# A change to a kernel

A Trainium2 kernel in raw Bass. Each change is traced through the code before it is run; then its result is given, and at the end why.

## The inputs

From the reference program:

~~~python
D_MODEL = 1024
BATCH = 1
SEQ = 1024
DEPTH = 2
DEC_BATCH = 8
DEC_SEQ = 4
PAST_LEN = 8192
PAGE_SIZE = 128
N_EVEN = (DEPTH + 1) // 2
N_ODD = DEPTH // 2
GLA_HEADS = 4
GLA_V_WIDTH = D_MODEL // 2
GLA_DV = GLA_V_WIDTH // GLA_HEADS
GLA_DK = GLA_DV // 2
GLA_K_WIDTH = GLA_HEADS * GLA_DK
GLA_RANK = 16
GLA_TAU = 16.0
GLA_CHUNK = 16
S5_WIDTH = D_MODEL - GLA_V_WIDTH
S5_GROUP = 16
S5_GROUPS = S5_WIDTH // S5_GROUP
S5_STATE = 64
LRU_WIDTH = D_MODEL
LRU_BLOCKS = 8
LRU_BLOCK = LRU_WIDTH // LRU_BLOCKS
LRU_C = 8.0
CONV_WIDTH = 4
D_FF = 4 * D_MODEL
NORM_EPS = 1e-6
EVEN_IN_WIDTH = 2 * GLA_K_WIDTH + 2 * GLA_V_WIDTH + GLA_RANK + S5_WIDTH
kernel_name = 'hybrid_gla_s5_rglru_step'
~~~

The reference program's inputs, by name, type and shape:

~~~text
x_prompt: float32 [1, 1024, 1024]
x_sample: float32 [8, 4, 1024]
state_gla: float32 [1, 8, 4, 64, 128]
state_s5_re: float32 [1, 8, 32, 64]
state_s5_im: float32 [1, 8, 32, 64]
state_lru: float32 [1, 8, 1024]
state_conv: float32 [1, 8, 3, 1024]
norm_mix_even: float32 [1, 1024]
w_in_even: float32 [1, 1024, 2064]
gla_w_a2: float32 [1, 16, 256]
gla_b_a2: float32 [1, 256]
gla_norm: float32 [1, 512]
s5_a_re: float32 [1, 32, 64]
s5_a_im: float32 [1, 32, 64]
s5_log_dt: float32 [1, 32]
s5_b_re: float32 [1, 32, 64, 16]
s5_b_im: float32 [1, 32, 64, 16]
s5_c_re: float32 [1, 32, 16, 64]
s5_c_im: float32 [1, 32, 16, 64]
s5_d: float32 [1, 32, 16]
s5_w_glu: float32 [1, 512, 512]
s5_b_glu: float32 [1, 512]
w_out_even: float32 [1, 1024, 1024]
norm_mix_odd: float32 [1, 1024]
w_in_odd: float32 [1, 1024, 2048]
conv_w: float32 [1, 4, 1024]
conv_b: float32 [1, 1024]
lru_w_r: float32 [1, 8, 128, 128]
lru_b_r: float32 [1, 1024]
lru_w_i: float32 [1, 8, 128, 128]
lru_b_i: float32 [1, 1024]
lru_lam: float32 [1, 1024]
w_out_odd: float32 [1, 1024, 1024]
norm_mlp: float32 [2, 1024]
w_up: float32 [2, 1024, 4096]
w_down: float32 [2, 4096, 1024]
norm_final: float32 [1024]
~~~

## The kernel

This version passes the check below. Parts that the changes do not touch are left out, as marked.

~~~python
from contextlib import ExitStack
import concourse.bass as bass
from concourse import mybir
F32 = mybir.dt.float32
F32R = mybir.dt.float32r
ALU = mybir.AluOpType
ACT = mybir.ActivationFunctionType
P = 128
D = 1024
KT = D // P
SEQ = 1024
NB, NS = 8, 4
T = SEQ + NB * NS
# ... lines 14 to 33 left out
       "count": (360, 488)}
NCST = 488
class Chain:
    def __init__(self, eng, sem):
        self.eng, self.sem, self.n, self.var, self.per = eng, sem, 0, None, 0
    def run(self, ins):
        self.n += 1
        return ins.then_inc(self.sem, 1)
    def value(self):
        return self.n if self.var is None else self.var * self.per + self.n
    def wait(self):
        self.eng.wait_ge(self.sem, self.value())
    def link(self, ins):
        self.run(ins)
        self.wait()
    def loop(self, var, per):
        self.var, self.per, self.first = var, per, self.n
    def end(self, trips):
        assert self.n - self.first == self.per, (self.n - self.first, self.per)
        self.var, self.n = None, self.first + self.per * trips
def index(names):
    return {name: n for n, name in enumerate(names)}
HG = FT // 2
ODD_W = ["xb0", "xb1", "xb2"]
for _n in range(1, KT):
    ODD_W += [f"gate{_n - 1}"] + ([f"xb{_n + 2}"] if _n + 2 < KT else [])
ODD_W.append(f"gate{KT - 1}")
STREAM = index(["u0", "u1", "u2", "u3", "q0", "g0", "q1", "k0", "g1", "k1", "g2", "g3", "alr",
                "v0", "v1", "v2", "v3", "glu0", "glu1"] + [f"ez{j}" for j in range(KT // 2)]
               + [f"eo{j}" for j in range(KT // 2)]
               + ODD_W
               + [f"outo{m}" for m in range(KT)])
NT = len(STREAM)
RAW, SLOTS = 2, 4
POOL_LOADS = 27
ORDER = (6, 7, 4, 5, 2, 3, 0, 1)
UNITS = KT * 3
_odd = ["xb0", "xb1"]
for _n in range(KT):
    if _n < KT - 1:
        _odd += [f"r{_n}", f"gate{_n - 1}" if _n else "xb2", f"i{_n}"] + ([f"xb{_n + 2}"] if 0 < _n < KT - 2 else [])
_odd += [f"gate{KT - 2}", f"r{KT - 1}", f"i{KT - 1}", f"gate{KT - 1}"]
ACC = index(["u0", "u1", "u2", "norm0", "u3", "q0", "g0", "q1", "k0", "g1", "k1", "g2", "g3", "alr",
             "lg0", "v0", "lg1", "v2", "v1", "glu0", "glu1", "glu2", "glu3",
             "head0", "head1", "head2", "head3"] + [f"oute{m}" for m in range(KT)]
            + _odd + [f"outo{m}" for m in range(KT)])
S5R = index(["ab0t", "ab0r", "cd0a", "cd0b", "ab1t", "ab1r", "cd1a", "cd1b", "ef0a", "ef0b", "ab2t", "ab2r",
             "cd2a", "cd2b", "ef1a", "ef1b", "ab3t", "ab3r", "cd3a", "cd3b", "ef2a", "ef2b", "ef3a", "ef3b"])
XW, XB = 528, 264
UNIT = 512
RING_AT = (3584, 0, 3072)
F0, F1 = 1, 0
A11, S1, S2, S4, S3, A12, A22 = range(7)
D_S1, D_S4, D_A11, D_S2, D_S3, D_A22, D_A12 = range(7)
D_BLOCK = ((1, 1), (0, 1), (0, 0), (0, 1), (1, 1), (1, 0), (0, 0))
# ... lines 89 to 95 stand in the diff
LAST_MARK = UP_MARKS + TURN_MARKS * TURNS + UP_MARKS + DOWN_MARKS
LAST_EV = UP_EVS + TURN_EVS * TURNS + UP_EVS + KT
LAST_UNIT = UP_UNITS + TURN_UNITS * TURNS + UP_UNITS + DOWN_UNITS
W_SUMS, H_SUMS = 8, 6
H_COUNT = PAIR_UNITS * TURNS + 4
TURN_SQS, TURN_RELUS = 6, 4
SQ_COUNT, RELU_COUNT = TURN_SQS * TURNS + 4, TURN_RELUS * TURNS + 2
X_PARTS = 28
X_ORDER = (ORDER, tuple(range(KT)))
X_ROWS = ((4, 5, 6, 7, 2, 3, 0, 1), tuple(range(KT)))
PARTS_REST = [(name, i) for i in range(4) for name in ("t2", "b22")] + [(name, i) for name in ("t3", "b21", "n4") for i in range(4)]
PARTS = ([(name, i) for i in range(4) for name in ("b11", "t1")] + PARTS_REST,
         [("b11", 0), ("t1", 0), ("b11", 1), ("t1", 1), ("b11", 2), ("b11", 3), ("t1", 2), ("t1", 3)] + PARTS_REST)
X_COUNT = tuple({part: n + 1 for n, part in enumerate(parts)} for parts in PARTS)
X_SLOT = {part: n for n, part in enumerate(
    [("t1", 2), ("t1", 3)] + [(name, i) for i in range(4) for name in ("t2", "b22")]
    + [("b21", i) for i in range(4)] + [("n4", 0), ("n4", 1)])}
SPLIT = {}
_at = 0
for _name, _n in (("norm0", KT), ("z", 4), ("zg", 4), ("o", 4), ("norm2", KT), ("mix", 8)):
    SPLIT[_name] = _at
    _at += _n
SSQ_N = KT - 1
NSUM = ((0, 0, 512), (1, 512, 1024), (0, 1024, T))
L = 8
NC = SEQ // L
PQ = 4
GQ = 8
NG = 4
CW = NC + 2 * NB
YW = NC + NB
GC = 128
NGC = SEQ // GC
BL = 16
NBL = GC // BL
LR = 96
MAGIC = 1.5 * 2.0 ** 23
CUT12 = 1.5 * 2.0 ** 13
TWO_PI_1, TWO_PI_2 = 6.28125, 0.0019353071795864769
def trunk_kernel(nc, x_t, w_stream, w_mlp, par_d, par5_d, cst_d, w_a2, w_ri, st_gla, odd_lru, odd_conv,
                 y_t, s5_out, lru_out, conv_out, gla_p, gla_s):
    u_scr = nc.dram_tensor("u_scratch", (NG, P, L, CW), F32, kind="Internal").ap()
    y_scr = nc.dram_tensor("y_scratch", (NG, P, GQ, YW), F32, kind="Internal").ap()
    t_scr = nc.dram_tensor("t_scratch", (NG, (2 * L - 1) * 16, P), F32, kind="Internal").ap()
    z_scr = nc.dram_tensor("z_scratch", (NG, P, T), F32, kind="Internal").ap()
    g_scr = nc.dram_tensor("g_scratch", (NG, P, T), F32, kind="Internal").ap()
    xz_scr = nc.dram_tensor("xz_scratch", (KT, P, T), F32, kind="Internal").ap()
    with ExitStack() as ctx:
        def sem(name):
            return ctx.enter_context(nc.semaphore(name))
        def sb(stack, name, shape, dt=F32):
            return stack.enter_context(nc.sbuf_tensor(name, shape, dt))
        with ExitStack() as spare:
            QM1 = sb(spare, "QM1", [P, 2 * T])
            QI1 = sb(spare, "QI1", [P, 2 * SEQ])
# ... lines 151 to 163 left out
        with ExitStack() as spare:
            TH = sb(spare, "TH", [P, 2, T], F32R)
            TR = sb(spare, "TR", [P, 4, XW], F32R)
# ... lines 167 to 217 left out
                S = sb(gla, "S", [P, 2, P])
# ... lines 219 to 221 left out
        X = sb(ctx, "X", [P, KT, T])
# ... lines 223 to 231 left out
        with ExitStack() as area:
            XZ = sb(area, "XZ", [P, 4, XW], F32R)
        XP = sb(ctx, "XP", [P, 3 + SEQ + 7 * NB])
        WRI = sb(ctx, "WRI", [P, 2, 2, P])
        acc = ctx.enter_context(nc.psum_tensor("acc", [P, 2, NCH, 512], F32))
        ms = ctx.enter_context(nc.psum_tensor("ms", [P, 2, 512], F32))
# ... lines 238 to 247 left out
        glb = acc[:, :, :, :].rearrange("p s c n -> p (s c) n")
        SKV = ((5, 1), (0, 3))
        GLB = (3, 4, 5, 0, 1, 2)
        def z_bank(u):
            b = ms[:, 1, :] if u % 2 else glb[:, GLB[4], :] if u < 20 else ms[:, 0, :]
# ... lines 253 to 282 left out
        mark = [sem("mark0"), sem("mark1")]
        evict = [sem("evict0"), sem("evict1")]
# ... lines 285 to 314 left out
            return par[:, PAR[name][0] + n:PAR[name][0] + n + 1]
        def p5c(name):
            return p5[:, PAR5[name][0]:PAR5[name][1]]
        def c_(name):
            return cst[:, CST[name][0]:CST[name][1]]
        def cut(ap):
            return ap.rearrange("p (c n) -> p c n", n=CH)
        def bank(t):
            return acc[:, t % 2, :, 0:CH]
        def cols_of(c):
            return slice(c * CH, (c + 1) * CH)
        def done_wait(eng, name):
            t = ACC[name]
            eng.wait_ge(acc_done[t % 2], t // 2 + 1)
        def read_wait(eng, name):
            t = ACC[name]
            eng.wait_ge(acc_read[t % 2], t // 2 + 1)
        def s5_done_wait(eng, name):
            eng.wait_ge(s5_done, S5R[name] + 1)
        def s5_read_wait(eng, name):
            eng.wait_ge(s5_read, S5R[name] + 1)
        def split_wait(eng, n, per=0):
            eng.wait_ge(w_ready, per + (n + 1))
        def sq_base(r):
            return KT + 4 + KT * (r - 1)
        def sq_row(r, i):
            return 3 if i == 0 else 1 if i == KT - 1 and r % 2 else (i - 1) % 3
        def sq_used(r, i):
            return 5 if i == KT - 1 and r % 2 else 0
        def pieces(x):
            return x.rearrange("p a b -> p (a b)")
        def xs(layer, name, i, part):
            if name == "b11":
                return pieces((HH, HL)[part][:, 2:4, :])[:, i * XW:(i + 1) * XW]
            if name == "t1" and i < 2:
                return XZ[:, 2 * i + part, :]
            if name == "n4" and i > 1:
                return TR[:, 2 * (i - 2) + part, :]
            if name == "t3":
                return pieces((WH, WL)[part][:, :, :])[:, UNIT + i * XW:UNIT + (i + 1) * XW]
            n = X_SLOT[name, i]
            return (XH, XL)[part][:, X_ROWS[layer][n // 2], n % 2 * XW:(n % 2 + 1) * XW]
        def x_temp(name, i):
            n = 2 * i + ("c3", "c2").index(name)
            return pieces(HB[:, 4 * (n // 4):4 * (n // 4) + 2, :])[:, n % 4 * XW:(n % 4 + 1) * XW]
        def ring(w, at):
            at = RING_AT[at] if at < 3 else (at - 2) * UNIT
            return pieces(w[:, :, :])[:, at:at + UNIT]
        def halves(x):
            return x.rearrange("p (a b) -> p a b", a=2)
        RAWS = (WR, WD)
        W_A11, W_A12 = ([w[:, F0, c * UNIT:(c + 1) * UNIT] for w in RAWS] for c in range(2))
        W_A21, W_A22 = ([w[:, F1, c * UNIT:(c + 1) * UNIT] for w in RAWS] for c in range(2))
        W_SUM = (cst[:, :], sum1[:, :])
        D_A11_AT, D_A21_AT = ([w[:, F0, c * UNIT:(c + 1) * UNIT] for w in RAWS] for c in range(2))
# ... lines 370 to 376 stand in the diff
                tuple(pieces(HB[:, u:u + 2, :])[:, 3 * XW:4 * XW] for u in (0, 4))))
        HID_ROW = (TT[:, 0, :], HV0[:, :])
        SN = tuple((h[0][0], h[1][1], h[0][1]) for h in HID)
        SN_OF = tuple((B_X[g], B_Y[g], B_X[g]) for g in range(2))
        REST_H = ((HH[:, 0, :], HL[:, 0, :]), (TH[:, 0, :], TH[:, 1, :]))
        END_H = tuple((HH[:, 2 + u, :], HL[:, 2 + u, :]) for u in range(2))
        def pair_h(part, d):
            return pieces((HH, HL)[part][:, 0:2, :])[:, d % 3 * XW:(d % 3 + 1) * XW]
        def pair_at(d):
            return PAIR_AT[d % 3]
        def pair_mark(d):
            return d // 2 * 5 + (5 if d % 2 else 1)
        def down_bank(m):
            return acc[:, (m + 1) % 2, :, 0:CH]
        def up_source(g, j):
            return (W_A11, W_SUM, W_A11, W_SUM, W_A21, W_A12, W_A22)[j][g]
        def pair_source(d):
            return (W_SUM, W_SUM, D_A11_AT, W_SUM, D_A21_AT, D_A22_AT, D_A12_AT)[d // 2][d % 2]
        def pair_h_source(d):
            p, k = d // 2, d % 2
            return (HID[0][k][1], HID[1][k][1], HID[0][k][0], HID[0][k][1], HID[0][k][0], HID[0][k][1], HID[1][k][0])[p]
        def down_source(g, j):
            return RAWS[g][:, :, 2 * P * j:2 * P * (j + 1)]
        ident, tri = c_("ident"), c_("tri").rearrange("p (i n) -> p i n", i=NBL)
        def VV(q):
            return (VH0, VH1)[(q + 1) % 2][:, 0:2 * PQ * YW].rearrange("p (r q n) -> p r q n", r=2, q=PQ)
        def HV(q):
            return (VH0, VH1)[(q + 1) % 2][:, :].rearrange("p (r q n) -> p r q n", r=2, q=PQ)
        def YR(q):
            return (VH0, VH1)[(q + 1) % 2][:, 0:L * YW].rearrange("p (l n) -> p l n", l=L)
        def GV(q):
            flat = G if q == 0 else UR[:, :, :].rearrange("p l n -> p (l n)")
            return flat[:, 0:2 * PQ * NC].rearrange("p (r q n) -> p r q n", r=2, q=PQ)
        RS0 = TT[:, 1, :]
        RAW_U = (TT[:, 0, :], G[:, 0:T], Q[:, 0, :], Q[:, 1, :])
        YG = G[:, :].rearrange("p (g n) -> p g n", g=GQ)
        ALR = UR[:, :, :].rearrange("p l n -> p (l n)")[0:LR, 0:T]
        block = ctx.enter_context(nc.Block())
        @block.sync
        def _(sp):
            sp.dma_start(par[:, :], par_d).then_inc(par_in, 16)
            for k in range(KT):
                if k == 6:
                    sp.dma_start(p5[:, :], par5_d).then_inc(par5_in, 16)
                sp.dma_start(X0[:, k, :], x_t[k]).then_inc(x_in[k], 16)
            sp.dma_start(cst[:, 0:NCST], cst_d).then_inc(cst_in, 16)
            for half in range(LR // 16):
                sp.dma_start(wa2[16 * half:16 * half + 16, :], w_a2).then_inc(wa2_in, 16)
            def store_u(q):
                sp.wait_ge(ur_done, q + 1)
                sp.dma_start(u_scr[q], UR[:, :, :]).then_inc(u_out, 16)
            def load_u(q):
                sp.wait_ge(u_out, 16 * (q + 1))
                if q >= 2:
                    s5_done_wait(sp, f"ef{q - 2}b")
# ... lines 432 to 514 left out
            for i, k in enumerate(ORDER):
# ... lines 516 to 520 left out
                sp.dma_start(X[:, k, :], xz_scr[k]).then_inc(x_in[k], 16)
# ... lines 522 to 561 left out
            for c in range(NCH):
                for k in range(0, KT, 2):
                    sp.wait_ge(y_ready, c * KT + k + 2)
                    sp.dma_start(y_t.rearrange("k p t -> p k t")[:, k:k + 2, cols_of(c)], X[:, k:k + 2, cols_of(c)])\
# ... lines 566 to 569 left out
        def _(pool):
# ... lines 571 to 577 left out
            def mlp(layer):
                def h_sum(out, a, b, op):
                    return pool.tensor_tensor(out, a, b, op).then_inc(pair_h_sum, 1)
                def turn(i):
                    m, u, h = i * TURN_MARKS + 2 * UP_MARKS, i * TURN_UNITS + 2 * UP_UNITS, i * H_SUMS + H_SUMS * TURNS * layer
                    sq, ready = i * TURN_SQS + SQ_COUNT * layer, i * PAIR_UNITS + H_COUNT * layer
                    def adding(p, q):
                        pool.wait_ge(mark[layer], m + (5 * p + q + 2))
# ... lines 586 to 617 left out
        def _(pe):
# ... lines 619 to 820 left out
            def gla_front(it):
# ... lines 822 to 831 left out
                for i in range(NBL):
                    at, keys = (c * NBL + i) * 2 * BL, (i + 1) * BL
                    last = pe.matmul(glb[0:keys, GLB[b], i * 2 * BL:(i + 1) * 2 * BL], KX[:, b, i * GC:i * GC + keys],
                                     QM[p][:, at:at + 2 * BL], start=True, stop=True)
                last.then_inc(sc_done, 1)
            def gla_back(it):
# ... lines 838 to 841 left out
                if c:
                    pe.wait_ge(s_ready, it)
                    pe.matmul(glb[:, GLB[2 + b], 0:2 * GC], S[:, p, :], QI[p][:, c * 2 * GC:(c + 1) * 2 * GC],
                              start=True, stop=False)
                for e in range(2):
                    h = 2 * p + e
                    last = pe.matmul(glb[:, GLB[2 + b], e * GC:(e + 1) * GC], V[:, c, h * P:(h + 1) * P],
# ... lines 849 to 853 left out
                for e in range(2):
                    h = 2 * p + e
                    last = pe.matmul(glb[64 * e:64 * e + 64, GLB[5], 0:P], KTR[:, b, 64 * e:64 * e + 64],
# ... lines 857 to 872 left out
            def sample_scores():
# ... lines 874 to 877 left out
                for p in range(2):
                    last = pe.matmul(glb[0:32, GLB[0], p * 64:(p + 1) * 64], KN[p][:, SEQ:T], QM[p][:, 2 * SEQ:2 * T],
                                     start=True, stop=True)
                last.then_inc(sm_done, 1)
            def sample_outputs(p):
# ... lines 883 to 886 left out
                for e in range(2):
                    h, at = 2 * p + e, p * 64 + e * 32
                    pe.matmul(glb[:, GLB[2], at:at + 32], vs[:, h * P:(h + 1) * P], SC[0:32, 0, at:at + 32],
                              start=(h == 0), stop=False, skip_group_check=True)
                two = glb[:, GLB[2], p * 64:(p + 1) * 64].rearrange("p (e n) -> p e n", e=2)
# ... lines 892 to 896 left out
            def sample_states(p):
                pe.wait_ge(smk_ready, p + 1)
                pe.wait_ge(s_ready, 2 * NGC)
                for s in range(NB):
                    for e in range(2):
                        h = 2 * p + e
                        last = pe.matmul(glb[64 * e:64 * e + 64, GLB[SKV[p][s // 4]], (s % 4) * P:(s % 4 + 1) * P],
# ... lines 904 to 929 left out
            for h in range(4):
                t = ACC[f"head{h}"]
                pe.wait_ge(sq_done, KT + h + 1)
                claim(t)
                for c in range(NCH):
                    last = mm(acc[:, t % 2, c, 0:CH], ones[:, :], TT[:, h % 2, cols_of(c)], True, True)
                last.then_inc(acc_done[t % 2], 1)
                if h == 1:
                    for u in range(20, 23):
                        z_unit(u)
            z_unit(23)
            def first_outputs():
                n, t = STREAM["eo0"], ACC["oute0"]
                split_wait(pe, n)
                for pair in ((0, 1), (2, 3)):
                    for j in range(2):
                        if pair[0] == 0:
                            claim(t + j)
                        for k in pair:
                            if j == 0:
                                pe.wait_ge(xl_done, SPLIT["o"] + k + 1)
                            for c in range(NCH):
                                for i, (w, x) in enumerate(PASSES):
                                    last = mm(acc[:, (t + j) % 2, c, 0:CH],
                                              w[:, n % SLOTS, j * 512 + k * P:j * 512 + (k + 1) * P],
                                              XOPS[x](k)[:, cols_of(c)], k == 0 and i == 0, k == 3 and i == 2)
                        if pair[1] == 3:
                            last.then_inc(acc_done[(t + j) % 2], 1)
            first_outputs()
            for j in range(2, KT):
                n, t, last = STREAM["eo0"] + j // 2, ACC[f"oute{j}"], j == KT - 1
                split_wait(pe, n)
                claim(t)
                product(t, lambda k: n % SLOTS, lambda k: (j % 2) * 512 + k * P, XOPS, ks=(2, 3, 0, 1) if last else range(4),
                        free=last)
            def norm_row(r):
                pe.wait_ge(ssq_add, SSQ_N * r)
                for b, lo, hi in NORMS:
                    pe.matmul(b[:, 0:hi - lo], ones[:, :], TT[:, 3, lo:hi], start=True, stop=True).then_inc(sum_done, 1)
            def mlp(layer, r):
                def segment(out, at, name, start, stop, first, norms=None):
                    for h in range(2):
                        for i in range(4):
                            if first and h == 0:
                                pe.wait_ge(xs_ready, X_PARTS * layer + X_COUNT[layer][name, i])
                            hi, lo = (halves(xs(layer, name, i, part)) for part in range(2))
                            for j, (w, x) in enumerate(((WH, hi), (WH, lo), (WL, hi))):
                                last = pe.matmul(out[:, h, :], ring(w, at)[:, i * P:(i + 1) * P], x[:, h, :],
                                                 start=start and i == 0 and j == 0, stop=stop and i == 3 and j == 2,
                                                 skip_group_check=True)
                    last.then_inc(mark[layer], 1)
                def up(g, units, evs, snaps, first=False):
                    def at(j):
                        pe.wait_ge(u_ready[layer], units + (j + 1))
                        return UP_AT[g][j]
# ... lines 985 to 991 stand in the diff
                        read_wait(pe, "oute7" if layer == 0 else "outo7")
                    elif not g:
                        pe.wait_ge(evict[layer], evs)
                    segment(B_Y[g], at(S1), "t1", True, False, first)
                    snapped(1)
                    segment(B_X[g], at(S2), "t2", False, False, first)
                    if first:
                        norm_row(r)
                    snapped(2)
                    segment(B_Y[g], at(S4), "b22", False, True, first)
                    snapped(3)
                    segment(B_X[g], at(S3), "t3", False, False, first)
                    if first:
                        pe.wait_ge(sum_read, 3 * (r - 1) + 1)
                    if g:
                        pe.wait_ge(evict[layer], evs - 1)
                    segment(B_Z[g], at(A12), "b21", True, True, first)
                    pe.wait_ge(evict[layer], evs + 2)
                    segment(B_X[g], at(A22), "n4", False, True, first)
                def pair(units, evs, hiddens):
                    for d in range(PAIR_UNITS):
                        p, k = d // 2, d % 2
                        pe.wait_ge(u_ready[layer], units + (d + 1))
                        pe.wait_ge(h_ready, hiddens + (H_COUNT * layer + d + 1))
                        high, low = (halves(pair_h(part, d)) for part in range(2))
                        at = pair_at(d)
# ... lines 1018 to 1024 stand in the diff
                                for j, (w, x) in enumerate(((WH, high), (WH, low), (WL, high))):
                                    last = pe.matmul(B_PAIR[q][:, h, :], ring(w, at)[:, q * P:(q + 1) * P], x[:, h, :],
                                                     start=p in (D_S1, D_A11, D_A12) and k == 0 and j == 0,
                                                     stop=p in (D_S4, D_A22, D_A12) and k == 1 and j == 2,
                                                     skip_group_check=True)
                            if k == 1 or q == 3:
                                last.then_inc(mark[layer], 1)
                def down_weight(w, spots, m, k):
                    at = (1 - k) * 2 * P + m % 2 * P
                    return ring(w, spots[m // 2])[:, at:at + P]
                def down(spots, units, evs, hiddens, rows):
                    pe.wait_ge(h_ready, H_COUNT * layer + hiddens)
                    for m in range(KT):
                        if m % 2 == 0:
                            pe.wait_ge(u_ready[layer], units + (m // 2 + 1))
                        pe.wait_ge(evict[layer], evs(m))
                        for k in range(2):
                            high, low = rows[k]
                            for c in range(NCH):
                                for i, (w, h) in enumerate(((WH, high), (WH, low), (WL, high))):
                                    last = mm(down_bank(m)[:, c, :], down_weight(w, spots, m, k), h[:, cols_of(c)],
                                              k == 0 and i == 0, k == 1 and i == 2)
                        last.then_inc(mark[layer], 1)
                def first_sum():
                    pe.wait_ge(fin_add, SSQ_N)
                    mm(ms[:, 0, 0:CH], ones[:, :], TT[:, 3, cols_of(0)], True, True).then_inc(sum_done, 1)
                def add_square(q):
                    c, m = q // KT, q % KT
                    pe.wait_ge(fin_sq, q + 1)
                    if q == 2 * KT:
                        pe.wait_ge(sum_read, 10)
                    mm(ms[:, c % 2, 0:CH], ones[:, :], TT[:, m % 4, cols_of(c)], m == 0, m == KT - 1)\
                        .then_inc(sum_done if m == KT - 1 else fin_used, 1)
                def last_down(spots):
                    pe.wait_ge(h_ready, H_COUNT * layer + H_COUNT)
                    for c in range(NCH):
                        for m in range(KT):
                            q = c * KT + m
                            b = q % 6
                            if q in (0, 2, 4, 6):
                                pe.wait_ge(u_ready[layer], LAST_UNIT + q // 2 + 1)
                            if q in (0, 3):
                                pe.wait_ge(evict[layer], LAST_EV - (q == 0))
                            if q >= 6:
                                pe.wait_ge(fin_read, q - 5)
                            for k in range(2):
                                for i, (w, h) in enumerate(((WH, HH), (WH, HL), (WL, HH))):
                                    last = mm(acc[:, 1 - b // 3, b % 3, 0:CH], down_weight(w, spots, m, k), h[:, 2 + k, cols_of(c)],
                                              k == 0 and i == 0, k == 1 and i == 2)
                            last.then_inc(fin_done, 1)
                            if q == KT + 3:
                                first_sum()
                            if q >= KT + 4:
                                add_square(q - 4)
                    for q in range(NCH * KT - 4, NCH * KT):
# ... lines 1080 to 1085 left out
                with pe.Fori(0, TURNS) as i:
                    units, evs, snaps = i * TURN_UNITS + UP_UNITS, i * TURN_EVS + UP_EVS, i * 6 + 3
                    up(1, units, evs, snaps)
                    pair(units + UP_UNITS, evs + ODD_EVS, i * PAIR_UNITS)
                    up(0, units + (UP_UNITS + PAIR_UNITS), evs + (ODD_EVS + PAIR_EVS), snaps + 3)
                units, evs = TURNS * TURN_UNITS + UP_UNITS, TURNS * TURN_EVS + UP_EVS
                up(1, units, evs, TURNS * 6 + 3)
                down(REST_AT, units + UP_UNITS, lambda m: evs + (3 if m == 0 else 4 if m == 1 else UP_EVS + m - 1),
# ... lines 1094 to 1109 left out
            pe.wait_ge(evict[0], LAST_EV + KT - 1)
            project("xb0", "xb0", xn=SPLIT["norm2"])
            pe.wait_ge(evict[0], LAST_EV + KT)
# ... lines 1113 to 1134 left out
        def _(act):
# ... lines 1136 to 1168 left out
            def square(r, i, k):
                if i >= 4:
                    act.wait_ge(ssq_add, SSQ_N * (r - 1) + max(i - 3, sq_used(r, i)))
                act.activation(TT[:, sq_row(r, i), :], X[:, k, :], ACT.Square).then_inc(sq_done, 1)
# ... lines 1173 to 1177 left out
            def up_hi(layer, g, j, free, raws, sums):
                if free is not None:
                    act.wait_ge(mark[layer], free)
# ... lines 1181 to 1187 left out
            def pair_hi(layer, d, free, raws, sums, again):
                p, k = d // 2, d % 2
                act.wait_ge(mark[layer], free)
# ... lines 1191 to 1200 left out
            def pair_h_hi(layer, d, free, sq, sums, t1s):
                p, k = d // 2, d % 2
                if d >= 3:
                    act.wait_ge(mark[layer], free)
# ... lines 1205 to 1215 left out
            def down_hi(layer, g, j, at, free, raws):
                act.wait_ge(mark[layer], free)
# ... lines 1218 to 1220 left out
            def x_split(r):
# ... lines 1222 to 1231 left out
                def plain(name, i, k, c):
                    if name != "b11":
                        free_row(X_SLOT[name, i])
                    act.activation(xs(layer, name, i, 0), X[:, k, c * XW:(c + 1) * XW], ACT.Identity, scale=p_col(G_NORM[r], k))\
# ... lines 1236 to 1248 left out
                def scaled(i):
                    act.activation(x_temp("c2", i), X[:, order[i], XW:2 * XW], ACT.Identity, scale=p_col(G_NORM[r], order[i]))\
# ... lines 1251 to 1267 left out
            def snapshot(layer, g, n, after):
                act.wait_ge(mark[layer], after)
# ... lines 1270 to 1327 left out
            def residual(r):
                def x_hi(i, k):
                    act.activation(XH[:, k, :], X[:, k, :], ACT.Identity, scale=p_col(G_NORM[r], k)).then_inc(xh_done, 1)
                act.preload_act_table_set(ROOTS)
                for m in range(KT):
                    act.wait_ge(evict[0], LAST_EV + m + 1)
# ... lines 1334 to 1339 left out
                    if m == 4:
                        act.wait_ge(mark[0], LAST_MARK + 4)
                        hi(POOL_LOADS + 1)
                act.wait_ge(mark[0], LAST_MARK + KT)
# ... lines 1344 to 1351 left out
            def last_norm():
# ... lines 1353 to 1360 left out
                for c in range(NCH):
                    for m in range(KT):
# ... lines 1363 to 1369 left out
                        act.activation(TT[:, row, cols_of(c)], X[:, m, cols_of(c)], ACT.Square).then_inc(fin_sq, 1)
# ... lines 1371 to 1582 left out
            for it in range(2 * NGC):
# ... lines 1584 to 1587 left out
                act.activation(Q[:, p, c * GC:(c + 1) * GC], glb[:, GLB[2 + b], 0:GC], ACT.Copy)
                act.activation(K[:, p, c * GC:(c + 1) * GC], glb[:, GLB[2 + b], GC:2 * GC], ACT.Copy).then_inc(o_read, 1)
# ... lines 1590 to 1600 left out
            four = glb[:, GLB[2], 0:128].rearrange("p (a e n) -> p a e n", a=2, e=2)
# ... lines 1602 to 1628 left out
            def mlp(layer):
                def squared(g, u, relus, evs):
# ... lines 1631 to 1633 left out
                    else:
                        act.wait_ge(evict[layer], evs)
# ... lines 1636 to 1640 left out
                def block_squared(u, c, relus, evs=None):
                    if evs is None:
                        act.wait_ge(t_ready, RELU_COUNT * layer + relus)
                    else:
                        act.wait_ge(evict[layer], evs)
# ... lines 1646 to 1651 left out
                def end_hi(u):
                    act.wait_ge(h_sq, SQ_COUNT * layer + SQ_COUNT - 1 + u)
                    if u:
                        act.activation(END_H[1][0][:, 0:XW], HID[1][1][0], ACT.Copy)
                        act.activation(END_H[1][0][:, XW:2 * XW], HID[1][1][1], ACT.Copy).then_inc(h_hi, 1)
# ... lines 1657 to 1665 left out
                def turn(i):
                    m, sums, raws = i * TURN_MARKS + UP_MARKS, i * 8 + 4, i * 32
                    units, sq, w, h = m + UP_MARKS, i * TURN_SQS, i * W_SUMS, i * H_SUMS
# ... lines 1669 to 1712 left out
                    e, up_raws = units + PAIR_MARKS, raws + 48
# ... lines 1714 to 1727 left out
                m, sums, raws = TURNS * TURN_MARKS + UP_MARKS, TURNS * 8 + 4, TURNS * 32
# ... lines 1729 to 1829 left out
        def _(dve):
            step = Chain(dve, dve_step)
            link = step.link
            def tt(out, a, b, op):
                return dve.tensor_tensor(out, a, b, op)
# ... lines 1835 to 2207 left out
            for m in range(4):
# ... lines 2209 to 2212 left out
                if m == 2:
                    dve.memset(glb[:, GLB[0]:GLB[1] + 1, 0:2 * GC], 0.0).then_inc(sc_zero, 1)
# ... lines 2215 to 2218 left out
            def mask_scores(it):
# ... lines 2220 to 2223 left out
                tt(SC[:, b, :].rearrange("p (e i n) -> p i e n", e=2, n=BL),
                   glb[:, GLB[b], 0:2 * GC].rearrange("p (i e n) -> p i e n", e=2, n=BL),
# ... lines 2226 to 2236 left out
            for it in range(2 * NGC):
# ... lines 2238 to 2246 left out
                if c == 0:
                    dve.tensor_copy(S[:, p, :], glb[:, GLB[5], 0:P]).then_inc(s_ready, 1)
                else:
                    dve.wait_ge(s_ready, it)
                    stt(S[:, p, :], S[:, p, :], gs[p][:, 4, c:c + 1], glb[:, GLB[5], 0:P], ALU.mult, ALU.add)\
# ... lines 2252 to 2267 left out
            tt(SC[0:32, 0, 0:128].rearrange("p (e n) -> p e n", e=4), glb[0:32, GLB[0], 0:128].rearrange("p (e n) -> p e n", e=4),
# ... lines 2269 to 2280 left out
            for p in range(2):
                dve.wait_ge(skv_done, p + 1)
                for b in range(2):
                    half = SS[p][:, 4 * b:4 * b + 4, :]
                    tt(half, half, glb[:, GLB[SKV[p][b]], :].rearrange("p (s n) -> p s n", s=4), ALU.add).then_inc(sst_ready, 1)
# ... lines 2286 to 2317 left out
            def add_to_residual(m, t, per5=0, before=None):
# ... lines 2319 to 2321 left out
                tt(cut(X[:, m, :]), cut(X[:, m, :]), bank(t), ALU.add).then_inc(acc_read[t % 2], 1)
# ... lines 2323 to 2347 left out
            def x_rests(r):
# ... lines 2349 to 2358 left out
                def x(i, c):
                    return X[:, order[i], c * XW:(c + 1) * XW]
# ... lines 2361 to 2442 left out
            def residual(r):
                def x_lo(i):
                    dve.wait_ge(xh_done, SPLIT[f"norm{r}"] + i + 1)
                    stt(XL[:, i, :], X[:, i, :], p_col(G_NORM[r], i), XH[:, i, :].bitcast(F32), ALU.mult, ALU.subtract)\
                        .then_inc(xl_done, 1)
                dve.wait_ge(evict[0], LAST_EV)
                for m in range(KT):
                    dve.wait_ge(mark[0], LAST_MARK + m + 1)
                    tt(cut(X[:, m, :]), cut(X[:, m, :]), down_bank(m), ALU.add).then_inc(evict[0], 1)
# ... lines 2452 to 2458 left out
                        lo_w(POOL_LOADS + 1)
                x_lo(KT - 1)
                sum_square(r, KT - 2)
                sum_square(r, KT - 1)
                lo_w(POOL_LOADS + 2)
                lo_w(POOL_LOADS + 3)
            def mlp(layer):
                r = 2 * layer + 1
                def relu(out, x, columns):
                    return stt(out, x, 0.0, columns, ALU.max, ALU.mult)
                def c12(g, m, n):
                    dve.wait_ge(snap, 3 * HG * layer + n + 3)
                    dve.wait_ge(mark[layer], m + 4)
                    tt(halves(HID[g][0][1]), halves(HID[g][0][1]), B_Y[g], ALU.add).then_inc(evict[layer], 1)
                def c22(g, m):
                    dve.wait_ge(mark[layer], m + 5)
                    tt(halves(HID[g][1][1]), halves(HID[g][1][1]), B_X[g], ALU.add).then_inc(evict[layer], 1)
                def c11(g, m):
                    dve.wait_ge(mark[layer], m + 6)
                    tt(halves(HID[g][0][0]), halves(HID[g][0][0]), B_Z[g], ALU.add).then_inc(evict[layer], 1)
                def first_relu(g, e):
                    dve.wait_ge(evict[layer], e + 3)
                    relu(HID_ROW[g], HID_ROW[g], RS[:, :]).then_inc(t_ready, 1)
                def block_relu(u, c, e=None):
                    if e is not None:
                        dve.wait_ge(evict[layer], e)
                    relu(HID[1][u][c], HID[1][u][c], RS[:, c * XW:(c + 1) * XW]).then_inc(t_ready, 1)
                def c21_relu(m):
                    dve.wait_ge(mark[layer], m + 7)
                    relu(halves(HID[1][1][0]), B_X[1], halves(RS[:, 0:XW])).then_inc(evict[layer], 1)
                def second_relu(g, m):
                    dve.wait_ge(mark[layer], m + 7)
                    relu(halves(HID[g][1][0]), B_X[g], halves(RS[:, 0:XW])).then_inc(evict[layer], 1)
                    relu(HID[g][1][1], HID[g][1][1], RS[:, XW:2 * XW]).then_inc(evict[layer], 1)
                def rest_lo(u):
                    dve.wait_ge(h_hi, H_COUNT * layer + H_COUNT - 3 + u)
                    tt(REST_H[u][1], TT[:, u, :], REST_H[u][0].bitcast(F32), ALU.subtract).then_inc(h_ready, 1)
                def end_lo(u):
                    dve.wait_ge(h_hi, H_COUNT * layer + H_COUNT - 1 + u)
                    high, low = END_H[u]
                    if u:
                        tt(low[:, 0:XW], HID[1][1][0], high[:, 0:XW].bitcast(F32), ALU.subtract)
                        tt(low[:, XW:2 * XW], HID[1][1][1], high[:, XW:2 * XW].bitcast(F32), ALU.subtract).then_inc(h_ready, 1)
                    else:
                        tt(low, HV0[:, :], high.bitcast(F32), ALU.subtract).then_inc(h_ready, 1)
                def turn(i):
                    m, e, n, u = i * TURN_MARKS + UP_MARKS, i * TURN_EVS + UP_EVS, i * 6 + 3, i * TURN_UNITS + UP_UNITS
                    sums, raws, hs = i * 8 + 4, i * 32, i * PAIR_UNITS + H_COUNT * layer
                    def w_lo(d):
                        unit_lo(layer, pair_at(d), u + (UP_UNITS + d + 1), pair_source(d))
                    def x_lo(d):
                        dve.wait_ge(h_hi, hs + (d + 1))
                        tt(pair_h(1, d), pair_h_source(d), pair_h(0, d).bitcast(F32), ALU.subtract).then_inc(h_ready, 1)
                    def add(p, q):
                        dve.wait_ge(mark[layer], m + (UP_MARKS + 5 * p + q + 2))
# ... lines 2514 to 2519 stand in the diff
                    def s1_sum(k):
                        for f in (F0, F1):
                            dve.wait_ge(raw_in[k][f], 16 * HG * layer + raws + 32)
                        w_sum(W_SUM[k], D_A21_AT[k], D_A22_AT[k], ALU.add)
                    def s3_sum(k):
                        w_sum(D_A21_AT[k], D_A11_AT[k], D_A21_AT[k], ALU.subtract)
                    def s2_s4_sums(k):
                        dve.wait_ge(u_ready[layer], u + (UP_UNITS + k + 1))
                        w_sum(W_SUM[k], W_SUM[k], D_A11_AT[k], ALU.subtract)
                        dve.wait_ge(pair_w_sum, ws + (6 if k else 3))
                        w_sum(W_SUM[k], D_A12_AT[k], W_SUM[k], ALU.subtract)
                    second_relu(0, m - UP_MARKS)
                    up_lo(layer, 1, S1, u + 2)
                    up_lo(layer, 1, S2, u + 3)
                    up_sum(layer, 1, S4, sums, None, u + 2)
                    up_lo(layer, 1, S4, u + 4)
                    for k in range(2):
                        dve.wait_ge(h_sq, SQ_COUNT * layer + i * TURN_SQS + (k + 1))
                        tt(HID[0][k][1], HID[0][k][1], HID[0][k][0], ALU.subtract).then_inc(pair_t1, 1)
                    up_lo(layer, 1, S3, u + 5)
                    s1_sum(0)
                    s3_sum(0)
                    up_lo(layer, 1, A12, u + 6)
                    c12(1, m, n)
                    up_lo(layer, 1, A22, u + 7)
                    block_relu(0, 1, e + 1)
                    c22(1, m)
                    w_lo(0)
                    x_lo(0)
                    block_relu(1, 1, e + 2)
                    s2_s4_sums(0)
                    c11(1, m)
                    s1_sum(1)
                    w_lo(1)
                    x_lo(1)
                    c21_relu(m)
                    s2_s4_sums(1)
# ... lines 2557 to 2564 stand in the diff
                        x_lo(2 * p + 1)
                        if p == 1:
                            s3_sum(1)
# ... lines 2568 to 2583 stand in the diff
                    up_lo(layer, 0, S2, u + 24)
                    up_sum(layer, 0, S4, sums + 4, None, u + 23)
                    up_lo(layer, 0, S4, u + 25)
                    up_lo(layer, 0, S3, u + 26)
                    up_lo(layer, 0, A12, u + 27)
                    c12(0, m + (UP_MARKS + PAIR_MARKS), n + 3)
                    c22(0, m + (UP_MARKS + PAIR_MARKS))
                    up_lo(layer, 0, A22, u + 28)
                    up_sum(layer, 1, S1, sums + 8, raws + 48)
                    up_lo(layer, 1, A11, u + 29)
                    up_sum(layer, 1, S3, sums + 8)
                    up_sum(layer, 1, S2, sums + 8)
                    c11(0, m + (UP_MARKS + PAIR_MARKS))
                    first_relu(0, e + (ODD_EVS + PAIR_EVS))
                n4 = x_rests(r)[-1]
                c12(0, 0, 0)
                c22(0, 0)
                up_lo(layer, 0, A22, 7)
                for i in range(4):
                    n4(i)
                up_sum(layer, 1, S1, 4, 16)
                up_lo(layer, 1, A11, 8)
                up_sum(layer, 1, S3, 4)
                up_sum(layer, 1, S2, 4)
                c11(0, 0)
                dve.wait_ge(rs_ready, 1 + 2 * layer)
                first_relu(0, 0)
                with dve.Fori(0, TURNS) as i:
                    turn(i)
                m, e, n, u = TURNS * TURN_MARKS + UP_MARKS, TURNS * TURN_EVS + UP_EVS, TURNS * 6 + 3, TURNS * TURN_UNITS + UP_UNITS
                sums = TURNS * 8 + 4
                def add(k):
                    dve.wait_ge(mark[layer], m + (UP_MARKS + k + 1))
                    tt(cut(X[:, k, :]), cut(X[:, k, :]), down_bank(k), ALU.add).then_inc(evict[layer], 1)
                second_relu(0, m - UP_MARKS)
                up_lo(layer, 1, S1, u + 2)
                up_lo(layer, 1, S2, u + 3)
                up_sum(layer, 1, S4, sums, None, u + 2)
                up_lo(layer, 1, S4, u + 4)
                rest_lo(0)
                up_lo(layer, 1, S3, u + 5)
                up_lo(layer, 1, A12, u + 6)
                rest_lo(1)
                c12(1, m, n)
                c22(1, m)
                up_lo(layer, 1, A22, u + 7)
                unit_lo(layer, REST_AT[0], u + 8, down_source(0, 0))
                c11(1, m)
                first_relu(1, e)
                unit_lo(layer, REST_AT[1], u + 9, down_source(0, 1))
                second_relu(1, m)
                unit_lo(layer, REST_AT[2], u + 10, down_source(0, 2))
                add(0)
                add(1)
                end_lo(0)
# ... lines 2639 to 2650 left out
            def last_norm():
                def scale(c, k):
                    row = X[:, k, cols_of(c)]
                    stt(row, row, p_col("g_final", k), RS[:, cols_of(c)], ALU.mult, ALU.mult).then_inc(y_ready, 1)
                dve.wait_ge(evict[1], LAST_EV)
                for c in range(NCH):
                    for m in range(KT):
# ... lines 2658 to 2660 left out
                        tt(X[:, m, cols_of(c)], X[:, m, cols_of(c)], acc[:, 1 - b // 3, b % 3, 0:CH], ALU.add)\
# ... lines 2662 to 2862 left out
~~~

## The check

Each version is built for the chip and then run in the instruction-level simulator with its race detector on. The run must end, and the outputs must be finite and agree with the reference within bounds. A version can fail by a data race, a semaphore race, a deadlock, NaN or inf, wrong values, a read of memory that it has not written, or a refusal by the build. The simulator fills memory that was never written with NaN and refuses most reads of bytes that still belong to an earlier tile.

## Change 1, to the kernel above

~~~diff
--- before.py
+++ after.py
@@ -89,7 +89,7 @@
 UP_AT = ((0, 1, 2, 0, 1, 2, 1), (0, 1, 2, 0, 1, 2, 0))
 PAIR_AT, REST_AT, END_AT = (1, 2, 0), (1, 2, 0, 1), (3, 4, 5, 6)
 UP_MARKS, UP_EVS, UP_UNITS, DOWN_MARKS, DOWN_UNITS = 7, 5, 7, KT, 4
-PAIR_MARKS, PAIR_EVS, PAIR_UNITS = 35, 28, 14
+PAIR_MARKS, PAIR_EVS, PAIR_UNITS = 35, 21, 14
 ODD_EVS = 4
 TURNS = HG // 2 - 1
 TURN_MARKS, TURN_EVS, TURN_UNITS = 2 * UP_MARKS + PAIR_MARKS, UP_EVS + ODD_EVS + PAIR_EVS, 2 * UP_UNITS + PAIR_UNITS
@@ -370,7 +370,7 @@
         D_A12_AT, D_A22_AT = ([w[:, F1, c * UNIT:(c + 1) * UNIT] for w in RAWS] for c in range(2))
         B_MS, B_01, B_23, B_45 = ms[:, :, 0:XB], glb[:, 0:2, 0:XB], glb[:, 2:4, 0:XB], glb[:, 4:6, 0:XB]
         B_X, B_Y, B_Z = (B_MS, B_01), (B_01, B_45), (B_45, B_MS)
-        B_PAIR = (B_MS, B_45, B_23, B_01)
+        B_PAIR, B_MID = (B_MS, B_23, B_45, B_01), glb[:, 2:6, 0:XB].rearrange("p (q h) n -> p q h n", q=2)
         NORMS = ((glb[:, 4, XB:XB + 32], 1024, T), (glb[:, 2, :], 0, 512), (glb[:, 3, :], 512, 1024))
         HID = (tuple(tuple(TT[:, u, c * XW:(c + 1) * XW] for c in range(2)) for u in range(2)),
                (tuple(HV0[:, c * XW:(c + 1) * XW] for c in range(2)),
@@ -985,7 +985,7 @@
                     def snapped(n):
                         pe.wait_ge(snap, 3 * HG * layer + snaps + n)
                     if not first:
-                        pe.wait_ge(evict[layer], evs - (2 if g else 3))
+                        pe.wait_ge(evict[layer], evs - 2)
                     segment(B_X[g], at(A11), "b11", True, False, first)
                     if first:
                         read_wait(pe, "oute6" if layer == 0 else "outo6")
@@ -1018,7 +1018,7 @@
                         for q in range(4):
                             if k == 0:
                                 if p:
-                                    pe.wait_ge(evict[layer], evs + (4 * (p - 1) + q + 1))
+                                    pe.wait_ge(evict[layer], evs + (3 * (p - 1) + (1, 2, 2, 3)[q]))
                                 elif q in (0, 3):
                                     pe.wait_ge(evict[layer], evs - (0 if q else 1))
                             for h in range(2):
@@ -2514,6 +2514,11 @@
                         a, c = D_BLOCK[p]
                         x = halves(X[:, 4 * a + q, c * XW:(c + 1) * XW])
                         tt(x, x, B_PAIR[q], ALU.add).then_inc(evict[layer], 1)
+                    def add_mid(p):
+                        dve.wait_ge(mark[layer], m + (UP_MARKS + 5 * p + 4))
+                        a, c = D_BLOCK[p]
+                        x = X[:, 4 * a + 1:4 * a + 3, c * XW:(c + 1) * XW].rearrange("p q (h n) -> p q h n", h=2)
+                        tt(x, x, B_MID, ALU.add).then_inc(evict[layer], 1)
                     ws = i * W_SUMS + W_SUMS * TURNS * layer
                     def w_sum(out, a, b, op):
                         tt(out, a, b, op).then_inc(pair_w_sum, 1)
@@ -2557,8 +2562,7 @@
                     w_lo(2)
                     x_lo(2)
                     add(0, 0)
-                    add(0, 1)
-                    add(0, 2)
+                    add_mid(0)
                     add(0, 3)
                     for p in range(1, 6):
                         w_lo(2 * p + 1)
@@ -2568,16 +2572,16 @@
                             block_relu(0, 0)
                         w_lo(2 * p + 2)
                         x_lo(2 * p + 2)
-                        for q in range(4):
-                            add(p, q)
+                        add(p, 0)
+                        add_mid(p)
+                        add(p, 3)
                     w_lo(13)
                     x_lo(13)
                     up_sum(layer, 0, S1, sums + 4, raws + 48)
                     up_lo(layer, 0, A11, u + 22)
                     add(6, 0)
-                    add(6, 1)
                     up_lo(layer, 0, S1, u + 23)
-                    add(6, 2)
+                    add_mid(6)
                     add(6, 3)
                     up_sum(layer, 0, S3, sums + 4)
                     up_sum(layer, 0, S2, sums + 4)
~~~

### Trace

1. The hunks, in the diff's order.
   - (a) `PAIR_EVS` goes from 28 to 21. It feeds `TURN_EVS`, `LAST_EV`, and every `evict[layer]` target formed from them.
   - (b) `B_PAIR` swaps entries 1 and 2 (PSUM pairs `glb` 2-3 and 4-5). New view `B_MID` covers `glb` banks 2..5, columns 0:264.
   - (c) In `up`, the first `evict` wait for g=0 goes from `evs - 3` to `evs - 2`.
   - (d) In `pair`, PE's wait becomes `3 * (p - 1) + (1, 2, 2, 3)[q]`.
   - (e) New `add_mid(p)` on DVE: waits on `mark`, touches rows 4a+1 and 4a+2 of `X`, increments `evict` once.
   - (f) For p=0, adds 1 and 2 become one `add_mid`.
   - (g) The same for p=1..5 and p=6. For p=6 the middle add now follows `up_lo(layer, 0, S1, u + 23)`.

2. Counts for (a). The DVE pair phase gives 3 increments for p=0, 5*3 = 15 for p=1..5 and 3 for p=6, so 21. The odd up gives `c12`, `c22`, `c11` and `c21_relu`, 4 in all, equal to `ODD_EVS`. The even up gives `c12`, `c22`, `c11` and, at the top of the next turn, two in `second_relu`, 5 in all. `TURN_EVS` is 5+4+21 = 30, and a DVE turn makes 2+4+21+3 = 30. `first_relu(0, e + (ODD_EVS + PAIR_EVS))` waits for e+25+3, which is `c11(0)`. The printed targets stay consistent. Some ACT callers of `squared` and `block_squared` are left out, so their `evict` arguments cannot be read.

3. Marks. Does `add_mid` wait for enough? PE increments `mark` with `if k == 1 or q == 3`: mark 5p+1 after k=0, q=3, then 5p+2..5p+5 for k=1, q=0..3. `add_mid` waits for 5p+4, the end of k=1, q=2. The Trainium skill's TensorE page states that matmuls start and complete in program order, so the increment on the last matmul of q=2 covers q=1 as well. Both bank pairs are complete. The number of marks is unchanged, so `pair_mark` and the Pool's `adding` waits keep their meaning.

4. Mapping for (b). With "(q h)", `B_MID[:, 0]` is banks 2 and 3, `B_MID[:, 1]` is banks 4 and 5. PE now writes q=1 to `B_23` and q=2 to `B_45`. `add_mid` pairs index 0 with `X` row 4a+1 and index 1 with 4a+2, as q=1 and q=2 did before. The column split "(h n)" with h=2 gives 264 columns per half, as `halves` does. No swap of values results; with the old order of `B_PAIR` it would have.

5. Is the new operand legal? `X` gives steps 1056, 264, 1 with counts 2, 2, 264; `B_MID` gives 1024, 512, 1 with the same counts. Each has three free dimensions. The skill's page on DVE operands calls the tensor_tensor layout three 3-D patterns; the left open point is whether partitions count. `mask_scores` already uses "p i e n" on `SC` in `tt`, with i and e exchanged so that they cannot merge, so three free dimensions fit. Only one input is in PSUM, and the dtype is fp32. Reading several banks in one instruction is in `add_to_residual` too, where `bank(t)` spans three. Bounds: bank 5 is the last of six, row 4*1+2 = 6 is below 8, column 1056 equals T.

6. PE reuse for (d). For p=1: q=0 waits evs+1 (`add(0,0)`, B_MS), q=1 and q=2 wait evs+2 (`add_mid(0)`, banks 2..5), q=3 waits evs+3 (`add(0,3)`, B_01). For p=4 the targets are evs+10, 11, 11, 12, where p=0..2 gave 9 and the three adds of p=3 give 10..12. For p=6 they are evs+16, 17, 17, 18; p=5 ends at 18. Each overwrite or accumulation waits for its own read. While `add_mid(p)` reads 2..5, PE can be only in q=3 (B_01) or the next q=0 (B_MS), so no bank is shared. The `start` flag of one q clears only its own bank.

7. p=0 after the swap: q=1 now takes B_23 and q=2 B_45, both with no wait. Is either still in use? B_45 was `B_Y[1]`; its last reader `c12(1)` is the first evict of the odd up, and PE passed `evict` evs+2 before `n4`. Its snapshots were passed by the `snapped` waits. B_23 in the first turn held `NORMS` sums. Those are read to form `RS`; `dve.wait_ge(rs_ready, ...)` stands before `first_relu(0, 0)` and therefore before `second_relu`, whose evict PE awaits with `evs - 1` in the odd up. In later turns B_23 was last read by `add_mid(6)`, and the even up waited for all of the pair's evicts. Earlier use at q=1 is therefore ordered.

8. Hunk (c). The even up starts with evs = the pair's end. The last three evicts are `add(6,0)` at evs-2, `add_mid(6)` at evs-1, `add(6,3)` at evs. `B_X[0]` is B_MS, read by `add(6,0)`, so evs-2 is exact; evs-3 would be early. `B_Y[0]` = B_01 waits for evs, and `B_Z[0]` = B_45 comes after that. The first even up skips this wait, and g=1 keeps evs-2, which is `c11(0)` of five.

9. Can (g) block? DVE now does `up_lo` S1 before freeing banks 2..5. PE finishes p=6 on evicts of p=5 alone, and its k=1 part has no evict wait. It then runs `b11` after `add(6,0)` and the A11 unit, both issued before `up_lo` S1. Whatever pair mark, or mark of that first segment, frees the S1 slot can be reached without `add_mid(6)`. `add(6,3)` already followed this `up_lo`. In the loop `add_mid(p)` waits on a mark that needs only operands DVE supplied earlier with `x_lo(2 * p + 1)` and `w_lo(2 * p + 1)`. No cycle appears.

10. DVE against its own writes in `X`. Blocks repeat at p=0/4, 1/3 and 2/6. For p=3, mark 19 requires PE to have passed evs+8 at k=0 of p=3 (`add_mid(2)`), after `add_mid(1)` at evs+5. The wait on the mark thus confirms the earlier write of those rows. Neighbours `add(p,0)` and `add(p,3)` touch rows 4a and 4a+3, disjoint from the middle rows.

11. Later consumers. `residual` and `last_norm` use `LAST_EV`, which follows `TURN_EVS`; `down` uses `TURNS * TURN_EVS + UP_EVS`. Each `X` add has the same operands and order per element, so rounding does not change.

12. Weighing. No fault was found. The riskiest new access is `tt(x, x, B_MID, ...)` over four banks that PE is about to reuse; `evs + (3 * (p - 1) + (1, 2, 2, 3)[q])` together with the 5p+4 mark closes it. What remains is a left-out `evict` target with a literal number in ACT. The forecast is a pass.

Verdict before the run: it passes the check (chance of passing: 92 in 100).

### Result

The version passed the check. It also gave the right result on a Trainium2 chip.

## Why change 1 passed

A near version failed with a data race:

~~~text
PsumBankConflict: PSUM bank conflict (core 0): PE WRITE(ms) and the earlier DVE READ(ms) both use PSUM bank 6, partitions 0-31, and nothing orders them: the earlier instruction is DVE instruction #639 and engine PE is only synchronized with DVE instructions through #638.
Prior Instruction I-12020 : DVE TensorTensor wait:S[mark0]>=R[DVE_tmp_12017] out=[dt.float32@X_set:[[8448, 128], [1, 528]]] in=[dt.float32@X_set:[[8448, 128], [1, 528]], dt.float32@ms_set:[[1024, 128], [512, 2], [1, 264]]] op=AluOpType.add  update:S[evict0]++1
[cut]
~~~

From that version to this one:

~~~diff
--- before.py
+++ after.py
@@ -986,5 +986,5 @@
                         pe.wait_ge(snap, 3 * HG * layer + snaps + n)
                     if not first:
-                        pe.wait_ge(evict[layer], evs - (2 if g else 3))
+                        pe.wait_ge(evict[layer], evs - 2)
                     segment(B_X[g], at(A11), "b11", True, False, first)
                     if first:
~~~

The version holds because every `evict` wait was recounted for three increments per pair block instead of four. The easiest place to break was the start of the even `up`. Its first segment, `segment(B_X[g], at(A11), "b11", True, False, first)`, writes `B_X[0]` = `B_MS`, which `add(6, 0)` on DVE still reads.

Block 6 now ends with `add(6, 0)`, `add_mid(6)`, `add(6, 3)`, so these reach evs-2, evs-1 and evs. The line `pe.wait_ge(evict[layer], evs - 2)` therefore waits for exactly the read of `B_MS`. With four adds, the same read stood at evs-3, which was the old target for g=0.

The near version kept `evs - (2 if g else 3)`. There evs-3 is `add(5, 3)`, one increment early. The message fits: a PE write to `ms` against a DVE `TensorTensor` add that reads `ms` into `X` and increments `evict0`. It says PE is synchronized only through #638. Likely that is work of `up_lo(layer, 0, A11, u + 22)`, printed just before `add(6, 0)`, which PE awaits through `at(A11)`; its body is left out.

The deciding rule is in the message: a PE write and a DVE read of one bank need an order. The PSUM page says the same hazard raises an error on the chip. The target number comes from the code.

The trace in hindsight. The forecast was right. Step 8 decided it: it placed `add(6,0)` at evs-2 and said "evs-3 would be early", exactly what the near version's run shows. Steps 2 and 6 recount correctly: 3 + 15 + 3 = 21 increments, 30 per turn, and targets 10, 11, 11, 12 for p=4.

Step 12 ranked the four-bank `add_mid` access as riskiest; the near failure lay in the wait of step 8 instead. Step 2 left ACT's `evict` targets open, and step 9 rested on the left-out body of `up_lo`; step 5 left operand legality partly open. The pass, on simulator and on chip, settles these for this version.

To carry over. When several increments of one semaphore are merged into fewer, recount every wait written as an offset back from the phase's end, and name the instruction each offset now reaches. An unchanged offset can fall one read short of the PSUM bank about to be overwritten.
